# A change to a kernel

A Trainium2 kernel in raw Bass. Each change is traced through the code before it is run; then its result is given, and at the end why.

## The inputs

From the reference program:

~~~python
D_MODEL = 1024
BATCH = 1
SEQ = 512
DEPTH = 1
CHUNK = 64
LEFT_CHUNKS = 8
HEAD_DIM = 64
N_HEADS_A = 8
N_HEADS_B = 8
WIDTH_A = N_HEADS_A * HEAD_DIM
WIDTH_B = N_HEADS_B * HEAD_DIM
MAX_REL = 128
N_REL = 2 * MAX_REL + 1
QUERY_BLOCK = 128
D_FF = 2816
CONV_WIDTH = 3
IN_WIDTH = 3 * WIDTH_A + 3 * WIDTH_B + 2 * D_MODEL
EPS = 1e-6
PLE_DIM = 256
HG_HEADS = 4
HG_DK = 128
HG_DV = 128
HG_KW = HG_HEADS * HG_DK
HG_VW = HG_HEADS * HG_DV
HG_CHUNK = 64
FOX_HEADS = 8
FOX_DH = 64
FOX_W = FOX_HEADS * FOX_DH
FOX_BLOCK = 128
D_FF_2 = ((-(-8 * D_MODEL // 3) + 255) // 256) * 256
OFF_HG_Q = 0
OFF_HG_F = OFF_HG_Q + HG_KW
OFF_HG_I = OFF_HG_F + HG_KW
OFF_HG_G = OFF_HG_I + HG_VW
OFF_FOX_Q = OFF_HG_G + HG_VW
OFF_FOX_K = OFF_FOX_Q + FOX_W
OFF_FOX_V = OFF_FOX_K + FOX_W
OFF_FOX_F = OFF_FOX_V + FOX_W
OFF_GATE = OFF_FOX_F + FOX_HEADS
IN_COLS = OFF_GATE + 2 * D_MODEL
_drawn_inputs = setup_inputs
def setup_inputs(seed=0):
    out = dict(first_inputs(seed))
    for name, value in second_inputs(seed + 1).items():
        if name != "x":
            out[name + "_2"] = value
    return out
def setup_inputs(seed=0):
    import zlib
    import numpy as np
    out = dict(_drawn_inputs(seed))
    spreads = {}
    factors = {'norm1_g': 5.031,
     'q_norm_g': 8.0,
     'k_norm_g': 8.0,
     'rel_bias': 4.553,
     'norm2_g': 3.615,
     'ffn_conv_b': 7.32,
     'norm_mix_g_2': 6.45,
     'hg_lb_logits_2': 8.0,
     'hg_onorm_g_2': 8.0,
     'fox_q_norm_g_2': 21.637,
     'fox_k_norm_g_2': 8.0,
     'norm_ffn_g_2': 18.077,
     'norm_ple_g_2': 64.0,
     'p_2': 2.67,
     'w_ple_gate_2': 3.974,
     'w_ple_proj_2': 2.673}
    for name, (base, spread) in spreads.items():
        noise = np.random.default_rng([zlib.crc32(name.encode()), seed]).standard_normal(out[name].shape)
        drawn = base * np.exp(spread * noise) if base else spread * noise
        out[name] = __import__('jax').numpy.asarray(drawn.astype(out[name].dtype))
    for name, factor in factors.items():
        out[name] = (out[name] * factor).astype(out[name].dtype)
    return out
~~~

## The kernel

This version passes the check below. Parts that the changes do not touch are left out, as marked.

~~~python
import concourse.bass as bass
from concourse import mybir
from contextlib import ExitStack
F32 = mybir.dt.float32
F32R = mybir.dt.float32r
U32 = mybir.dt.uint32
ALU = mybir.AluOpType
ACT = mybir.ActivationFunctionType
AX = mybir.AxisListType
P = 128
S = 512
TB = S // P
D = 1024
DC = D // P
FF = 2816
FC = FF // P
NH = 8
HD = 64
HH = 4
CH = 64
NREL = 257
EPS = 1e-6
NEG = -1e30
SPLIT_SLOTS = 8
RAW_SLOTS = 4
LEVELS = (32, 16, 8, 4, 2, 1)
PAIRS = NH // 2
STEPS = TB * PAIRS
ADDED = DC
LAG = 2
BEHIND = {"qA": 0, "up1": 1, "hf": 2, "up2": 3, "pgate": 4}
class Phase:
    def __init__(self, name, kc, groups):
        self.name, self.kc, self.groups = name, kc, groups
PHASES = [Phase(*a) for a in (
# ... lines 36 to 41 left out
PH = {}
_slot = _group = 0
for _p in PHASES:
    _p.slot0, _p.group0 = _slot, _group
    _slot += _p.kc * _p.groups
    _group += _p.groups
    PH[_p.name] = _p
SLOTS = _slot
OWNER = {name: "adad" for name in ("vA", "vB", "hi", "fv")}
# ... lines 51 to 56 left out
def taken_before(name, g, who):
    total = 0
    for p in PHASES:
        per = OWNER[p.name].count(who)
        if p.name == name:
            return g * per + total if per else total
        total += per * p.groups
    raise KeyError(name)
def previous_group(name, g):
    if g:
        return name, g - 1
    i = PHASES.index(PH[name])
    return (PHASES[i - 1].name, PHASES[i - 1].groups - 1) if i else None
def first_bank(name, g):
    return 4 if (name, g) in (("down1", 0), ("down2", 0), ("pproj", 1)) else 0
def by_tile(name, g):
    if name in ("out1", "out2", "down1", "down2", "pgate") and g == 1:
        return 4
    return 2 if name in ('gateF',) else 1
def make_schedule():
    s = []
    def run(names, plan=(), fill=True):
        behind = {}
        for at, step in plan:
# ... lines 81 to 92 left out
                    elif k == p.kc - 1 and (by_tile(name, g) < 4 or name == "pgate"):
# ... lines 94 to 98 left out
        assert not behind, behind
    def attention(kind, first, last):
        room = [min(i, STEPS - 1) % TB + 5 for i in range(STEPS + LAG + 1)]
        return [(first + sum(room[:i]) * (last - first + 1) // sum(room), ("att", kind, i))
                for i in range(len(room))]
    def head_norms(q, k, first, first_k, every_k):
        tiles = [(at + every * n // 2, x, n) for x, at, every in ((q, first, 3), (k, first_k, every_k)) for n in range(4)]
        return sorted([(at + 2, ("scale", x, n)) for at, x, n in tiles]
                      + [(at, ("square", x, n)) for at, x, n in tiles], key=lambda x: x[0])
    def residual(name, norm, plan=()):
        tile = ("unscaled", "x_square", "x_add")
        run([name + ":0"])
        run([name + ":1"], [(1 + j // 2, (what, norm, j)) for j in range(4) for what in tile] + list(plan))
        for n in range(4):
            s.extend([("take", name, 1, n, n + 1), ("unscaled", norm, 4 + n), ("x_square", norm, 4 + n)])
            if n:
                s.append(("x_add", norm, 3 + n))
        s.append(("x_add", norm, 7))
        s.extend(("fill", name, 1, k) for k in range(PH[name].kc - by_tile(name, 1), PH[name].kc))
# ... lines 118 to 144 left out
    residual("out2", 3)
    s.append(("up", "up2"))
    residual("down2", 4, [(4, ("pT",))])
    run(["pproj", "pgate"], [(1, ("sum", 4)), (4, ("sumsq", 4)), (4, ("rstd", 4)), (6, ("rtok", 4))] + [(7 + j, ("xback", j)) for j in range(8)])
    return s
SCHEDULE = make_schedule()
def transposed(i):
    if not 0 <= i < STEPS:
        return ()
    return (1,) if i % TB < 2 else (0, 1)
def transposed_before(i, unit):
    return sum(len(transposed(j)) for j in range(i)) + transposed(i).index(unit)
def chunks(q):
    return [c for c in (2 * q, 2 * q + 1) if c < 7]
def finished_pair(i):
    j = i - LAG - TB
    return j // TB if j >= 0 and j % TB == 0 and j // TB < PAIRS else None
def bank_uses():
    use, count = {}, [0] * 8
    def take(key, bank):
        use[key] = (bank, count[bank])
        count[bank] += 1
    for x in SCHEDULE:
        if x[0] == "start":
            take(("vec", 0), 7)
            for j in range(4, 8):
                take(("x", j), j)
        elif x[0] == "vec":
            take(x, 5)
        elif x[0] == "sumsq":
            take(("norm", x[1]), 4)
        elif x[0] == "rtok":
            take(x, 5)
        elif x[0] == "up":
            take(("norm", BEHIND[x[1]]), 4)
            for j in range(4, 8):
                use[(x[1], j)] = (j, count[j])
        elif x[0] == "scale":
            take(x, 6)
        elif x == ("foxf", 0):
            take(x, 5)
        elif x[0] == "att":
            kind, i = x[1:]
            if i < STEPS:
                for h in range(2):
                    take(("sc", kind, 2 * i + h), 4 + h)
            pair = finished_pair(i)
            if pair is not None:
                take(("out", kind, pair), 6)
            for unit in transposed(i - LAG):
                take(("pt", kind, i - LAG, unit), 6 + unit)
        elif x[0] == "hg_mm":
            for h in range(HH):
                take(("lev", x[1], h), 4 + h)
        elif x[0] == "hg_kt":
            for h in range(HH):
                take(("kt", h), 4 + h)
        elif x[0] == "hg_state":
            for c in chunks(x[1]):
                take(("st", c), 4 + c % 2)
        elif x[0] == "hg_out":
            if x[1] < TB:
                take(("ho", x[1]), 4 + x[1] % 2)
            if x[1] > 0:
                take(("hot", x[1] - 1), 7)
        elif x[0] == "take" and first_bank(x[1], x[2]) == 4:
            for n in range(4):
                take((x[1], n), 4 + n)
        elif x[0] == "pT":
            take(("pT", 0), 5)
            take(("pT", 1), 6)
        elif x[0] == "xback":
            take(x, 4 + (x[1] + 3) % 4)
    return use
USE = bank_uses()
def square_indices():
    index, n = {}, 0
    for x in SCHEDULE:
        if x[0] == "x_square" and x[2] > 0:
            n += 1
            index[("x_add", *x[1:])] = n
        elif x[0] == "square":
            n += 1
            index[("scale", *x[1:])] = n
    return index
SQUARE = square_indices()
CONSUMER = {n: step for step, n in SQUARE.items()}
SUMMED = [step for step in SQUARE if step[0] != "x_add"]
def two_block_kernel(nc, a, out):
    ctx = ExitStack()
    with ctx:
        KB = 1024
        base = nc.sbuf_base
        base += -base % (2 * KB)
        at = [base]
        def place(name, shape, dt=F32, offset=None):
            n = 4
            for d in shape[1:]:
                n *= d
            if offset is None:
                offset = at[0]
                at[0] += n + (-n % 64)
            return nc.alloc_sbuf_tensor_at(name, shape, dt, offset=offset)
# ... lines 248 to 251 left out
        w_hi = place("w_hi", [P, SPLIT_SLOTS, S], F32R)
        w_lo = place("w_lo", [P, SPLIT_SLOTS, S], F32R)
        ident = place("ident", [P, P])
# ... lines 255 to 275 left out
        rstd = place("rstd", [P, S])
        rtok = place("rtok", [P, 3, TB])
        U = at[0] + (-at[0] % (2 * KB))
        assert U + 112 * KB <= nc.sbuf_usable_end, (U, nc.sbuf_usable_end)
        def u(name, kb, shape, dt=F32):
            return place(name, shape, dt, offset=U + kb * KB)
# ... lines 282 to 300 left out
        after = [u(f"after{i}", 52 + 2 * i, [P, S]) for i in range(2)]
# ... lines 302 to 330 left out
        pproj = u("pproj", 0, [P, 8, S])
        xback = u("xback", 48, [P, 8, S])
        otok = u("otok", 32, [P, 8, S])
        ps = [ctx.enter_context(nc.psum_tensor(f"bank{i}", [P, S], F32)) for i in range(8)]
        bias_dram = nc.dram_tensor("bias_ext", (NH, 640), F32, kind="Internal").ap()
        c_dram = nc.dram_tensor("c_neg", (NH, S), F32, kind="Internal").ap()
        def sem(name):
            return ctx.enter_context(nc.semaphore(name))
        raw_full = [sem(f"raw_full{i}") for i in range(RAW_SLOTS)]
        hi_full, lo_full = sem("hi_full"), sem("lo_full")
        slot_used = sem("slot_used")
        tile_done = sem("tile_done")
        taken = {"a": sem("taken_act"), "d": sem("taken_dve")}
# ... lines 344 to 360 left out
        x_mean, rstd_ready = sem("x_mean"), sem("rstd_ready")
# ... lines 362 to 366 left out
        A = {kind: {n: sem(f"{n}{kind}") for n in (
# ... lines 368 to 370 left out
        mix_ready, mixhi_ready, mixlo_ready = sem("mix_ready"), sem("mixhi_ready"), sem("mixlo_ready")
        up_sem = {n: {k: sem(f"{n}_{k}") for k in (
            "scaled", "first", "conv1", "conv2", "silu", "prod", "hi", "lo")} for n in ("up1", "up2")}
        hgs = {n: sem(f"hg_{n}") for n in (
            "lb", "lb_exp", "fg", "log", "diff", "exp", "Q", "K", "lev_done", "zero", "eb",
            "el", "kt_done", "u_done", "state", "o_done", "o_sq", "o_ms", "o_rs", "o_tok",
            "ot_done", "y", "yhi", "ylo", "scale", "kd")}
        ff = {n: sem(f"fox_{n}") for n in (
            "w_hi", "w_lo", "mm", "x", "l", "c", "saved", "rows")}
        p_full, p_done, p_hi, p_lo = (sem(n) for n in ("p_full", "p_done", "p_hi", "p_lo"))
        xback_done, xback_ready = sem("xback_done"), sem("xback_ready")
        out_ready, out_full = sem("out_ready"), sem("out_full")
        def gate(name, j):
            return sig[name][j // 4][:, j % 4, :]
        def of_level(lev, t):
            if lev == 6:
                return t
            m = LEVELS[lev]
            return t.rearrange("p (n w) -> p n w", w=2 * m)[:, :, m:]
        def in_query_order(n, bank, rows):
            blocks = lambda t: t.rearrange("p (b t) -> p b t", t=P)
            return blocks(qk1["qA"][:, n, :])[:, :, ::-1], blocks(bank), blocks(rows)
        def row_scale(name, n):
            norm = {"vA": 0, "vB": 0, "hi": 1, "fv": 1, "pgate": 2}[name]
            return rtok[:, norm, n:n + 1]
        def row_scale_ready(e, name):
            e.wait_ge(rtok_ready, {"vA": 1, "vB": 1, "hi": 2, "fv": 2, "pgate": 3}[name])
        def kinds(kind):
            return {"B": ("qB", "kB", "vB", yB), "A": ("qA", "kA", "vA", yA), "F": ("fq", "fk", "fv", yF)}[kind]
        def slots_used(e, name, g, k):
            p = PH[name]
            if k == p.kc - 1:
                e.wait_ge(tile_done, (g + (p.group0 + 1)) * 4)
            else:
                before = p.slot0 - p.group0
                e.wait_ge(slot_used, g * (p.kc - 1) + (before + k + 1))
        def tile_ready(e, name, g, n):
            e.wait_ge(tile_done, g * 4 + (PH[name].group0 * 4 + n + 1))
        def tile_taken(e, name, g, n):
            who = OWNER[name][n]
            e.wait_ge(taken[who], taken_before(name, g, who) + (OWNER[name][:n + 1].count(who)))
        def bank_wait(e, key):
            b, n = USE[key]
            if n:
                e.wait_ge(bank_free[b], n)
            return ps[b]
# ... lines 417 to 441 left out
        def _(e):
# ... lines 443 to 465 left out
            def load(name, g, k, s):
                pos = (PH[name].slot0 + (g * PH[name].kc if isinstance(g, int) else 0) + k)
                if not (isinstance(g, int) and pos < RAW_SLOTS):
                    e.wait_ge(hi_full, s - (RAW_SLOTS - 1))
                    e.wait_ge(lo_full, s - (RAW_SLOTS - 1))
                pos %= RAW_SLOTS
                parts = source(name, k, g)
                for cols, src in parts:
                    dst = w_raw[:, pos, cols]
                    if name == "up1":
                        dst = dst.rearrange("p (t c) -> p t c", t=2)
                    e.dma_start(dst, src).then_inc(raw_full[pos], 32 // len(parts))
            for i, p in enumerate(PHASES):
                if p.name in ("up1", "up2"):
# ... lines 480 to 487 left out
                                for _ in range(5):
                                    next(small, None)
                if p.name == "vA":
                    e.wait_ge(rb_ready, 1)
                    e.dma_start(bias_dram, rb_ext[:, :]).then_inc(scratch_full, 16)
                    e.wait_ge(scratch_full, 16)
                    e.dma_start(bias_mask[:, :, :], bass.AP(bias_dram.tensor, 0, [[1, P], [640, NH], [1, S]])).then_inc(bias_full, 16)
                if p.name == "up2":
                    e.wait_ge(up_sem["up2"]["scaled"], 4)
                    e.dma_start(ptok[:, :, :], a["p_2"][0, 0].rearrange("(t p) c -> p t c", p=P)).then_inc(p_full, 16)
            for j in range(8):
                half, tb = j // TB, j % TB
                e.wait_ge(out_ready, j + 1)
                e.dma_start(out[0, tb * P:(tb + 1) * P, half * 512:(half + 1) * 512], otok[:, j, :]).then_inc(out_full, 16)
            e.wait_ge(out_full, 2 * TB * 16)
        @block.gpsimd
        def _(e):
            seq = [0]
            def link(ins):
                seq[0] += 1
                ins.then_inc(pool_seq, 1)
                e.wait_ge(pool_seq, seq[0])
            def lo(pos, s):
                e.wait_ge(hi_full, s + 1)
                e.tensor_tensor(w_lo[:, pos % SPLIT_SLOTS, :], w_raw[:, pos % RAW_SLOTS, :],
                                w_hi[:, pos % SPLIT_SLOTS, :].bitcast(F32), ALU.subtract).then_inc(lo_full, 1)
            link(e.memset(ident[:, :], 0.0))
            link(e.affine_select(out=ident[:, :], in_=ident[:, :], compare_op=ALU.not_equal, fill=1.0,
# ... lines 516 to 523 left out
            for x in SCHEDULE:
# ... lines 525 to 557 left out
                elif x[0] == "hg_decay":
                    e.wait_ge(x_ready, 3 * DC)
                    e.memset(hK[:, :, :], 0.0).then_inc(hgs["zero"], 1)
                elif x[0] == "hg_qk":
# ... lines 562 to 568 left out
        def tokens_of(t, kind):
            v = t.rearrange("p (b t) -> p b t", t=P)
            return v[:, :, ::-1] if kind == "A" else v
        def ring_free(e, kind, i):
            if i >= LAG:
                e.wait_ge(A[kind]["tr_done"], transposed_before(i - LAG, transposed(i - LAG)[-1]) + 1)
# ... lines 575 to 624 left out
        def conv_col(tap, tile, half):
            return bass.ds(tile + (53 + 44 * tap + FC * half), 1) if not isinstance(tile, int) else \
                slice(53 + 44 * tap + FC * half + tile, 54 + 44 * tap + FC * half + tile)
# ... lines 628 to 663 left out
        def up_groups(e, p, group):
            group(0, 0)
            group(1, 1)
            with e.Fori(1, p.groups // 2) as it:
                group(it * 2, 0)
                group(it * 2 + 1, 1)
            group(p.groups - 1, 0)
        @block.scalar
        def _(e):
            seq = [0]
            def link(ins):
                seq[0] += 1
                ins.then_inc(act_seq, 1)
                e.wait_ge(act_seq, seq[0])
            def hi(pos, s, name=None, g=None, k=None):
                r = pos % RAW_SLOTS
                e.wait_ge(raw_full[r], (s - pos) * (32 // RAW_SLOTS) + 32 * (pos // RAW_SLOTS + 1))
                if name:
                    slots_used(e, name, g, k)
                e.activation(w_hi[:, pos % SPLIT_SLOTS, :], w_raw[:, r, :], ACT.Copy).then_inc(hi_full, 1)
            table = [None]
            def uses(name):
                if table[0] != name:
                    e.preload_act_table_set(name + "_and_others")
                table[0] = name
            sq_n = [0]
            def squares_used(n):
                step = CONSUMER[n]
                if step[0] == "x_add":
                    e.wait_ge(added, step[2] + ADDED * (step[1] - 1) + 1)
                else:
                    e.wait_ge(sq_used, SUMMED.index(step) + 1)
            def square(src):
                n = sq_n[0]
                sq_n[0] += 1
                if n >= 2:
                    squares_used(n - 1)
                e.activation(sq_ring[n % 2][:, :], src, ACT.Square).then_inc(sq_ready, 1)
            def first_square(tb):
                e.wait_ge(x_full[tb], 16)
                e.activation(x_squares[:, tb, :], xtok[:, tb, :], ACT.Square, accum_out=xstat[:, tb:tb + 1]).then_inc(x_sums, 1)
            def first_copied(j):
                e.wait_ge(xt_done, j + 1)
                link(e.activation(xT[:, j, :], ps[j][:, :], ACT.Copy))
                e.nop().then_inc(x_odd, 1)
            def first_unscaled(j):
                if j not in (1, 3):
                    e.wait_ge(x_rest, (0, 2, 4, 5, 6, 7).index(j) + 1)
                e.activation(h_hi[:, j, :], xT[:, j, :], ACT.Copy, scale=vec[:, j:j + 1]).then_inc(uhi_ready, 1)
            def sum_first(norm):
                e.wait_ge(added, ADDED * norm)
                e.activation(sum_hi[:, :], sq_sum[:, :], ACT.Copy).then_inc(sum_hi_ready, 1)
            def root(norm):
                uses("natural_log_exp")
                e.wait_ge(x_mean, norm + 1)
                link(e.activation(work[3][:, :], ps[4][:, :], ACT.Ln, bias=EPS))
                e.nop().then_inc(bank_free[4], 1)
                e.activation(rstd[:, :], work[3][:, :], ACT.Exp, scale=-0.5).then_inc(rstd_ready, 1)
            for x in SCHEDULE:
                what = x[0]
# ... lines 724 to 748 left out
                elif what == "x_square":
                    _, norm, j = x
                    e.wait_ge(x_ready, norm * DC + j + 1)
                    if j == 0:
                        e.activation(sq_sum[:, :], xT[:, j, :], ACT.Square).then_inc(added, 1)
                    else:
                        square(xT[:, j, :])
                elif what == "unscaled":
                    _, norm, j = x
                    e.wait_ge(x_ready, norm * DC + j + 1)
                    e.activation(h_hi[:, j, :], xT[:, j, :], ACT.Copy,
                                 scale=vec[:, 8 * norm + j:8 * norm + j + 1]).then_inc(uhi_ready, 1)
                elif what == "sum":
                    sum_first(x[1])
                elif what == "rstd":
                    root(x[1])
                elif what == "curve":
                    _, name, g = x
                    uses("silu" if name in ("hq", "hg") else "sigmoid")
                    tile_taken(e, name, g, 3)
                    t = {"hf": hk, "hq": hq, "hg": hgate}[name] if name in ("hf", "hq", "hg") else sig[name][g]
                    e.activation(t[:, :, :], t[:, :, :], ACT.Silu if name in ("hq", "hg") else ACT.Sigmoid).then_inc(curved[name], 1)
                elif what == "take":
                    _, name, g, first, end = x
                    if name == "pgate":
                        uses("sigmoid")
                    if name in ("vA", "vB", "hi", "fv", "pgate"):
                        row_scale_ready(e, name)
                    for n in range(first, end):
                        if OWNER[name][n] != "a":
                            continue
                        tile_ready(e, name, g, n)
                        bank = ps[first_bank(name, g) + n][:, :]
                        if name in vtok:
                            e.activation(vtok[name][:, n, :], bank, ACT.Copy, scale=row_scale(name, n)).then_inc(taken["a"], 1)
                        elif name == "pgate":
                            e.activation(gate(name, 4 * g + n), bank, ACT.Sigmoid, scale=row_scale(name, n)).then_inc(taken["a"], 1)
                        elif name == "pproj":
                            link(e.activation(pproj[:, 4 * g + n, :], bank, ACT.Copy))
                            e.nop().then_inc(taken["a"], 1)
                            if first_bank(name, g) == 4:
                                e.nop().then_inc(bank_free[4 + n], 1)
                    if name in ("branchB", "branchF"):
                        for n in range(4):
                            j = 4 * g + n
                            e.wait_ge(mix_ready, (DC if name == "branchF" else 0) + j + 1)
                            e.activation(mixed["1" if name == "branchB" else "2"][0][:, j, :], gate("gateB" if name == "branchB" else "gateF", j), ACT.Copy).then_inc(mixhi_ready, 1)
                elif what == "square":
                    tile_taken(e, x[1], 0, x[2])
# ... lines 798 to 801 left out
                elif what == "scale":
# ... lines 803 to 812 left out
                    e.nop().then_inc(bank_free[b], 1)
                    e.activation(t[:, :], t[:, :], ACT.Exp, scale=-0.5).then_inc(qkrs_ready, 1)
                elif what == "att":
                    uses("sigmoid" if x[1] == "B" else "natural_log_exp")
# ... lines 817 to 820 left out
                elif what == "foxw":
                    e.wait_ge(small_full, 32)
                    e.activation(wf_hi[:, :, :], wf_raw[:, :, :], ACT.Copy).then_inc(ff["w_hi"], 1)
                elif x == ("foxf", 1):
                    uses("natural_log_exp")
# ... lines 826 to 858 left out
                elif what == "hg_out":
                    if x[1] < TB:
# ... lines 861 to 868 left out
                        link(e.activation(hstat[:, pr, 1, :], hstat[:, pr, 0, :], ACT.Ln, bias=EPS, scale=1.0 / P))
                        e.activation(hstat[:, pr, 2, :], hstat[:, pr, 1, :], ACT.Exp, scale=-0.5).then_inc(hgs["o_rs"], 1)
                    if x[1] > 0:
                        pr = x[1] - 1
                        e.wait_ge(hgs["y"], pr + 1)
                        e.activation(yH[0][:, :, pr * P:(pr + 1) * P], work[2 + pr % 2][:, :].rearrange("p (h t) -> p h t", h=HH),
                                     ACT.Copy).then_inc(hgs["yhi"], 1)
                elif what == "pT":
                    for c in range(2):
                        b, use = USE[("pT", c)]
                        e.wait_ge(p_done, c + 1)
                        e.activation(pT_hi[:, c, :], ps[b][:, :], ACT.Copy).then_inc(p_hi, 1)
        def take_dve(e, name, g, first, end, link):
            if name == "pgate":
                for n in range(4):
                    j = 4 * g + n
                    tile_taken(e, "pgate", g, n)
                    tile_taken(e, "pproj", g, n)
                    e.wait_ge(xback_ready, j + 1)
                    link(e.tensor_tensor(otok[:, j, :], pproj[:, j, :], gate("pgate", j), ALU.mult))
                    e.tensor_tensor(otok[:, j, :], otok[:, j, :], xback[:, j, :], ALU.add).then_inc(out_ready, 1)
                return
            for n in range(first, end):
                if OWNER[name][n] != "d":
                    continue
                tile_ready(e, name, g, n)
                j = 4 * g + n
                bank = ps[first_bank(name, g) + n][:, :]
                if name in ("qA", "kA", "qB", "kB"):
                    e.wait_ge(rstd_ready, 1)
                elif name in ("hf", "hq", "hg", "fq", "fk"):
                    e.wait_ge(rstd_ready, 3)
                if name == "qA":
                    o, i_, r_ = in_query_order(n, bank, rstd[:, :])
                    e.tensor_tensor(o, i_, r_, ALU.mult).then_inc(taken["d"], 1)
                elif name == "qB":
                    e.scalar_tensor_tensor(out=qk1[name][:, n, :], in0=bank, scalar=HD ** -0.5, in1=rstd[:, :],
                                           op0=ALU.mult, op1=ALU.mult).then_inc(taken["d"], 1)
                elif name in ("kA", "kB", "fq", "fk"):
                    e.tensor_tensor(qk1[name][:, n, :], bank, rstd[:, :], ALU.mult).then_inc(taken["d"], 1)
                elif name in ("hf", "hq", "hg"):
                    t = {"hf": hk, "hq": hq, "hg": hgate}[name]
                    e.tensor_tensor(t[:, n, :], bank, rstd[:, :], ALU.mult).then_inc(taken["d"], 1)
                elif name in sig:
                    e.tensor_tensor(gate(name, j), bank, rstd[:, :], ALU.mult).then_inc(taken["d"], 1)
                elif name in vtok:
                    row_scale_ready(e, name)
                    e.tensor_scalar(vtok[name][:, n, :], bank, row_scale(name, n), None, ALU.mult).then_inc(taken["d"], 1)
                elif name == "pproj":
                    link(e.tensor_copy(pproj[:, j, :], bank))
                    e.nop().then_inc(taken["d"], 1)
                    if first_bank(name, g) == 4:
                        e.nop().then_inc(bank_free[4 + n], 1)
                elif name in ("branchA", "branchH"):
                    t = gate("gate" + name[-1], j)
                    e.wait_ge(curved["gate" + name[-1]], g + 1)
                    e.tensor_tensor(t, ps[n][:, :], t, ALU.mult).then_inc(taken["d"], 1)
                elif name in ("branchB", "branchF"):
                    second = "gateB" if name == "branchB" else "gateF"
                    t = gate(second, j)
                    e.wait_ge(curved[second], g + 1)
                    e.tensor_tensor(t, ps[n][:, :], t, ALU.mult).then_inc(taken["d"], 1)
                elif name in ("out1", "out2", "down1", "down2"):
                    k = {"out1": 1, "down1": 2, "out2": 3, "down2": 4}[name]
                    e.tensor_tensor(xT[:, j, :], bank, xT[:, j, :], ALU.add).then_inc(x_ready, 1)
                    e.wait_ge(x_ready, k * DC + j + 1)
                    e.nop().then_inc(taken["d"], 1)
                    if first_bank(name, g) == 4:
                        e.nop().then_inc(bank_free[4 + n], 1)
            if name in ("branchB", "branchF"):
                first, second = ("gateA", "gateB") if name == "branchB" else ("gateH", "gateF")
                for n in range(4):
                    t = gate(second, 4 * g + n)
                    e.wait_ge(taken["d"], taken_before(name, g, "d") + n + 1)
                    e.tensor_tensor(t, t, gate(first, 4 * g + n), ALU.add).then_inc(mix_ready, 1)
                for n in range(4):
                    j = 4 * g + n
                    e.wait_ge(mixhi_ready, (DC if name == "branchF" else 0) + j + 1)
                    m_hi, m_lo = mixed["1" if name == "branchB" else "2"]
                    e.tensor_tensor(m_lo[:, j, :], gate("gateB" if name == "branchB" else "gateF", j),
                                    m_hi[:, j, :].bitcast(F32), ALU.subtract).then_inc(mixlo_ready, 1)
        def outputs_rest(e, kind, pair, link):
            a_ = A[kind]
            e.wait_ge(a_["yhi"], pair + 1)
            b, use = USE[("out", kind, pair)]
            y = kinds(kind)[3]
            link(e.tensor_tensor(tokens_of(y[1][:, pair, :], kind), ps[b][:, :].rearrange("p (b t) -> p b t", t=P),
                                 tokens_of(y[0][:, pair, :], kind).bitcast(F32), ALU.subtract))
            e.nop().then_inc(bank_free[b], 1)
            e.nop().then_inc(a_["ylo"], 1)
# ... lines 959 to 1109 left out
                    e.tensor_tensor(hQ[:, :, :], hq[:, :, :], hE[:, :, :], ALU.mult).then_inc(hgs["scale"], 1)
                elif x[1] == 2:
                    e.tensor_copy(decay[:, :, :].rearrange("p h c -> p (h c)")[:, :, None], last(hE)).then_inc(hgs["scale"], 1)
                else:
                    e.wait_ge(hgs["el"], 1)
                    e.tensor_tensor(hK[:, :, :], hK[:, :, :], hk[:, :, :], ALU.mult).then_inc(hgs["scale"], 1)
# ... lines 1116 to 1158 left out
            def link(ins):
                seq[0] += 1
                ins.then_inc(dve_seq, 1)
                e.wait_ge(dve_seq, seq[0])
            def first_copied(j):
                e.wait_ge(xt_done, j + 1)
                link(e.tensor_copy(xT[:, j, :], ps[j][:, :]))
                e.nop().then_inc(x_rest, 1)
                if j >= 4:
                    e.nop().then_inc(bank_free[j], 1)
            def first_lo(j):
                e.wait_ge(uhi_ready, j + 1)
                e.scalar_tensor_tensor(out=h_lo[:, j, :], in0=xT[:, j, :], scalar=vec[:, j:j + 1],
                                       in1=h_hi[:, j, :].bitcast(F32), op0=ALU.mult, op1=ALU.subtract).then_inc(ulo_ready, 1)
            def sum_rest(norm):
                e.wait_ge(sum_hi_ready, norm)
                e.tensor_tensor(sum_lo[:, :], sq_sum[:, :], sum_hi[:, :].bitcast(F32), ALU.subtract).then_inc(sum_lo_ready, 1)
# ... lines 1176 to 1263 left out
                    e.tensor_tensor(wf_lo[:, :, :], wf_raw[:, :, :], wf_hi[:, :, :].bitcast(F32), ALU.subtract).then_inc(ff["w_lo"], 1)
# ... lines 1265 to 1295 left out
        def att_pe(e, kind, i):
            a_ = A[kind]
            qn, kn, vn, _ = kinds(kind)
            if i < STEPS:
# ... lines 1300 to 1308 left out
                n = (qb + 1) * P
                banks = [bank_wait(e, ("sc", kind, 2 * i + h)) for h in range(2)]
                for h in range(2):
                    r = slice(64 * h, 64 * h + 64)
                    e.matmul(banks[h][:, 0:n], qk1[qn][r, pair, qb * P:n], qk1[kn][r, pair, 0:n],
                             start=True, stop=True).then_inc(a_["sc_done"], 1)
            pair = finished_pair(i)
            if pair is not None:
                bank = bank_wait(e, ("out", kind, pair))
                if pair == 0:
                    tile_taken(e, vn, 0, 2)
# ... lines 1320 to 1331 left out
            for unit in transposed(j):
                bank = bank_wait(e, ("pt", kind, j, unit))
                blocks = j % TB + 1
                heads = (unit,) if blocks > 2 else (0, 1)
# ... lines 1336 to 1342 left out
        def _(e):
            def operand(name, k):
                if name.startswith("branch"):
                    y = {"B": yB, "A": yA, "H": yH, "F": yF}[name[-1]]
                    return y[0][:, k, :], y[1][:, k, :]
                if name.startswith("down"):
                    return g_hi[:, k, :], g_lo[:, k, :]
                if name == "pproj":
                    return pT_hi[:, k, :], pT_lo[:, k, :]
                x_hi, x_lo = mixed[name[-1]] if name.startswith("out") else (h_hi, h_lo)
                return x_hi[:, k, :], x_lo[:, k, :]
            def mean_square(norm):
                bank = bank_wait(e, ("norm", norm))
                e.wait_ge(sum_lo_ready, norm + 1)
                e.matmul(bank[:, :], mean_d[:, :], sum_hi[:, :], start=True, stop=False)
                e.matmul(bank[:, :], mean_d[:, :], sum_lo[:, :], start=False, stop=True).then_inc(x_mean, 1)
            def activations_ready(name, g, k):
                if not isinstance(g, int) or g:
                    return
                if name in BEHIND:
                    e.wait_ge(ulo_ready, BEHIND[name] * DC + k + 1)
                elif name in ("out1", "out2"):
                    e.wait_ge(mixlo_ready, (DC if name == "out2" else 0) + k + 1)
                elif name.startswith("down") and k % 2 == 0:
                    e.wait_ge(up_sem["up" + name[-1]]["lo"], k + 2)
                elif name == "branchH" and k == 0:
                    e.wait_ge(hgs["ylo"], TB)
                elif name.startswith("branch") and name != "branchH":
                    e.wait_ge(A[name[-1]]["ylo"], k + 1)
                elif name == "pproj" and k == 0:
                    e.wait_ge(p_lo, 1)
            def tile_products(name, g, k, banks, n):
                p = PH[name]
                pos = (p.slot0 + (g * p.kc if isinstance(g, int) else 0) + k) % SPLIT_SLOTS
                x_hi, x_lo = operand(name, k)
                c = slice(n * P, (n + 1) * P)
                if name in ("vB", "vA", "fv", "hi", "pproj", "pgate"):
                    ops = [(x_hi[:, c], w_lo[:, pos, :]), (x_lo[:, c], w_hi[:, pos, :]), (x_hi[:, c], w_hi[:, pos, :])]
                else:
                    ops = [(w_lo[:, pos, c], x_hi), (w_hi[:, pos, c], x_lo), (w_hi[:, pos, c], x_hi)]
                for i, (l, r) in enumerate(ops):
                    mm = e.matmul(ps[banks + n][:, :], l, r, start=k == 0 and i == 0, stop=k == p.kc - 1 and i == 2)
                return mm
            def slot(name, g, k, banks, bank_check):
                p = PH[name]
                last = by_tile(name, g)
                first = p.kc - last
                if k > first:
                    return
                for kk in range(k, p.kc) if k == first else [k]:
                    activations_ready(name, g, kk)
                    e.wait_ge(lo_full, g * p.kc + (p.slot0 + kk + 1))
                for n in range(4):
                    if k == 0:
                        bank_check(n)
                    for kk in range(k, p.kc) if k == first else [k]:
                        mm = tile_products(name, g, kk, banks, n)
                        if n == 3 and kk < p.kc - 1:
                            mm.then_inc(slot_used, 1)
                    if k == first:
                        mm.then_inc(tile_done, 1)
            for x in SCHEDULE:
                what = x[0]
                if what == "start":
                    e.wait_ge(const_dve, 1)
                    for i in range(8):
                        e.matmul(ps[0][:, 0:P], mean_d[:, :].bitcast(F32), mean_d[:, :].bitcast(F32), start=True, stop=True)
                    e.wait_ge(const_ready, 1)
                    def turned(j, tb):
                        mm = e.transpose(ps[j][:, tb * P:(tb + 1) * P], xtok[:, tb, j * P:(j + 1) * P], ident[:, :])
                        if tb == TB - 1:
                            mm.then_inc(xt_done, 1)
                    for tb in range(TB):
# ... lines 1416 to 1418 left out
                        if tb == 0:
                            e.wait_ge(gain_full, 16)
                            e.transpose(ps[7][:, 0:8], vrows[0:8, 0, :], ident[0:8, 0:8]).then_inc(vec_done, 1)
                        if tb == 1:
                            bank_wait(e, ("x", 7))
                            turned(7, 0)
                        if tb:
                            turned(7, tb)
                    e.wait_ge(const_dve, 2)
                elif what == "vec":
                    bank = bank_wait(e, x)
                    e.wait_ge(vec_full, 16 * 14)
                    for i, n, c in ((0, 53, 0), (1, 88, 53), (2, 88, 141)):
                        mm = e.transpose(bank[:, c:c + n], vrows[0:n, i, :], ident[0:n, 0:n])
                    mm.then_inc(vec_done, 1)
                elif what == "sumsq":
                    mean_square(x[1])
                elif what == "rtok":
                    bank = bank_wait(e, x)
                    e.wait_ge(rstd_ready, x[1] + 1)
                    for tb in range(TB):
                        mm = e.matmul(bank[:, tb:tb + 1], rstd[:, tb * P:(tb + 1) * P], ident[:, 0:1], start=True, stop=True)
                    mm.then_inc(rtok_done, 1)
                elif what == "slot":
                    _, name, g, k = x
                    def check(n):
                        prev = previous_group(name, g)
                        if prev is None:
                            if n % 2:
                                e.wait_ge(x_odd, n // 2 + 1)
                            else:
                                e.wait_ge(x_rest, n // 2 + 1)
                        elif first_bank(name, g) == 4:
                            bank_wait(e, (name, n))
                            if prev[0] in ("up1", "up2"):
                                tile_taken(e, prev[0], prev[1] - 1, n)
# ... lines 1455 to 1464 left out
                        def check(n):
                            if isinstance(g, int) and g == 0:
                                tile_taken(e, *previous_group(name, 0), n)
                            elif isinstance(g, int) and g == 1:
                                b, use = USE[(name, 4 + n)]
                                e.wait_ge(bank_free[b], use)
                            else:
                                tile_taken(e, name, g - 2, n)
# ... lines 1473 to 1477 left out
                elif what == "scale":
                    bank = bank_wait(e, x)
                    e.wait_ge(sq_lo_ready, SUMMED.index(x) + 1)
                    n = SQUARE[x] - 1
                    e.matmul(bank[:, :], mean_h[:, :], sq_hi[n % 2][:, :], start=True, stop=False)
                    e.matmul(bank[:, :], mean_h[:, :], sq_lo[n % 2][:, :], start=False, stop=True).then_inc(sq_used, 1)
                elif what == "att":
                    att_pe(e, x[1], x[2])
                elif x == ("foxf", 0):
                    bank = bank_wait(e, x)
                    e.wait_ge(ff["w_lo"], 1)
                    for k in range(DC):
                        for i, (l, r) in enumerate(((wf_lo, h_hi), (wf_hi, h_lo), (wf_hi, h_hi))):
                            mm = e.matmul(bank[0:NH, :], l[:, k, :], r[:, k, :], start=k == 0 and i == 0, stop=k == DC - 1 and i == 2)
                    mm.then_inc(ff["mm"], 1)
                elif what == "hg_mm":
# ... lines 1494 to 1498 left out
                    for h in range(HH):
                        bank = bank_wait(e, ("lev", lev, h))
                        for pr in range(TB):
                            c = slice(pr * P, (pr + 1) * P)
                            mm = e.matmul(of_level(lev, bank[:, c]), k_[:, h, c], of_level(lev, q_[:, h, c]), start=True, stop=True)
                        mm.then_inc(hgs["lev_done"], 1)
                elif what == "hg_kt":
                    e.wait_ge(hgs["scale"], 3)
                    for h in range(HH):
                        bank = bank_wait(e, ("kt", h))
# ... lines 1509 to 1564 left out
_INS = ['x', 'norm1_g', 'w_in', 'q_norm_g', 'k_norm_g', 'rel_bias', 'w_branch_a', 'w_branch_b', 'w_out',
# ... lines 1566 to 1569 left out
def kernel(**inputs):
# ... lines 1571 to 1575 left out
    for name in _INS:
        v = np.ascontiguousarray(inputs[name])
        arrays[f"in_{name}"] = v
        aps[name] = nc.dram_tensor(f"in_{name}", v.shape, mybir.dt.from_np(v.dtype), kind="ExternalInput").ap()
    out = nc.dram_tensor("out_x", (1, S, D), F32, kind="ExternalOutput").ap()
# ... lines 1581 to 1584 left out
~~~

## The check

Each version is built for the chip and then run in the instruction-level simulator with its race detector on. The run must end, and the outputs must be finite and agree with the reference within bounds. A version can fail by a data race, a semaphore race, a deadlock, NaN or inf, wrong values, a read of memory that it has not written, or a refusal by the build. The simulator fills memory that was never written with NaN and refuses most reads of bytes that still belong to an earlier tile.

## Change 1, to the kernel above

~~~diff
--- before.py
+++ after.py
@@ -154,6 +154,7 @@
     return (1,) if i % TB < 2 else (0, 1)
 def transposed_before(i, unit):
     return sum(len(transposed(j)) for j in range(i)) + transposed(i).index(unit)
+PIECES = (slice(0, S // 2), slice(S // 2, S))
 def chunks(q):
     return [c for c in (2 * q, 2 * q + 1) if c < 7]
 def finished_pair(i):
@@ -215,6 +216,8 @@
             take(("pT", 1), 6)
         elif x[0] == "xback":
             take(x, 4 + (x[1] + 3) % 4)
+        elif x == ("slot", "pgate", 1, 0):
+            take("last", 7)
     return use
 USE = bank_uses()
 def square_indices():
@@ -380,6 +383,7 @@
         p_full, p_done, p_hi, p_lo = (sem(n) for n in ("p_full", "p_done", "p_hi", "p_lo"))
         xback_done, xback_ready = sem("xback_done"), sem("xback_ready")
         out_ready, out_full = sem("out_ready"), sem("out_full")
+        piece_done, piece_taken = sem("piece_done"), sem("piece_taken")
         def gate(name, j):
             return sig[name][j // 4][:, j % 4, :]
         def of_level(lev, t):
@@ -497,9 +501,10 @@
                     e.dma_start(ptok[:, :, :], a["p_2"][0, 0].rearrange("(t p) c -> p t c", p=P)).then_inc(p_full, 16)
             for j in range(8):
                 half, tb = j // TB, j % TB
-                e.wait_ge(out_ready, j + 1)
-                e.dma_start(out[0, tb * P:(tb + 1) * P, half * 512:(half + 1) * 512], otok[:, j, :]).then_inc(out_full, 16)
-            e.wait_ge(out_full, 2 * TB * 16)
+                for i, c in enumerate(PIECES if j == 7 else (slice(0, S),)):
+                    e.wait_ge(out_ready, j + i + 1)
+                    e.dma_start(out[0, tb * P:(tb + 1) * P, half * 512 + c.start:half * 512 + c.stop], otok[:, j, c]).then_inc(out_full, 16)
+            e.wait_ge(out_full, (2 * TB + 1) * 16)
         @block.gpsimd
         def _(e):
             seq = [0]
@@ -777,6 +782,12 @@
                     for n in range(first, end):
                         if OWNER[name][n] != "a":
                             continue
+                        if (name, g, n) == ("pgate", 1, 3):
+                            e.wait_ge(piece_done, 1)
+                            e.activation(gate(name, 7)[:, PIECES[0]], ps[3][:, 0:S // 2], ACT.Sigmoid, scale=row_scale(name, n)).then_inc(piece_taken, 1)
+                            tile_ready(e, name, g, n)
+                            e.activation(gate(name, 7)[:, PIECES[1]], ps[7][:, 0:S // 2], ACT.Sigmoid, scale=row_scale(name, n)).then_inc(taken["a"], 1)
+                            continue
                         tile_ready(e, name, g, n)
                         bank = ps[first_bank(name, g) + n][:, :]
                         if name in vtok:
@@ -882,11 +893,15 @@
             if name == "pgate":
                 for n in range(4):
                     j = 4 * g + n
-                    tile_taken(e, "pgate", g, n)
                     tile_taken(e, "pproj", g, n)
                     e.wait_ge(xback_ready, j + 1)
-                    link(e.tensor_tensor(otok[:, j, :], pproj[:, j, :], gate("pgate", j), ALU.mult))
-                    e.tensor_tensor(otok[:, j, :], otok[:, j, :], xback[:, j, :], ALU.add).then_inc(out_ready, 1)
+                    for i, c in enumerate(PIECES if j == 7 else (slice(0, S),)):
+                        if j == 7 and i == 0:
+                            e.wait_ge(piece_taken, 1)
+                        else:
+                            tile_taken(e, "pgate", g, n)
+                        link(e.tensor_tensor(otok[:, j, c], pproj[:, j, c], gate("pgate", j)[:, c], ALU.mult))
+                        e.tensor_tensor(otok[:, j, c], otok[:, j, c], xback[:, j, c], ALU.add).then_inc(out_ready, 1)
                 return
             for n in range(first, end):
                 if OWNER[name][n] != "d":
@@ -1371,6 +1386,15 @@
                     e.wait_ge(A[name[-1]]["ylo"], k + 1)
                 elif name == "pproj" and k == 0:
                     e.wait_ge(p_lo, 1)
+            def piece_products(k, i):
+                pos = (PH["pgate"].slot0 + PH["pgate"].kc + k) % SPLIT_SLOTS
+                x_hi, x_lo = operand("pgate", k)
+                t = slice(3 * P, 4 * P)
+                if k == 0 and i == 1:
+                    bank_wait(e, "last")
+                for m, (l, r) in enumerate(((x_hi, w_lo), (x_lo, w_hi), (x_hi, w_hi))):
+                    mm = e.matmul(ps[3 + 4 * i][:, 0:S // 2], l[:, t], r[:, pos, PIECES[i]], start=k == 0 and m == 0, stop=k == DC - 1 and m == 2)
+                return mm
             def tile_products(name, g, k, banks, n):
                 p = PH[name]
                 pos = (p.slot0 + (g * p.kc if isinstance(g, int) else 0) + k) % SPLIT_SLOTS
@@ -1395,6 +1419,14 @@
                 for n in range(4):
                     if k == 0:
                         bank_check(n)
+                    if (name, g, n) == ("pgate", 1, 3):
+                        for i in range(2):
+                            for kk in range(k, p.kc) if k == first else [k]:
+                                mm = piece_products(kk, i)
+                            if k == first and i == 0:
+                                mm.then_inc(piece_done, 1)
+                        mm.then_inc(tile_done if k == first else slot_used, 1)
+                        continue
                     for kk in range(k, p.kc) if k == first else [k]:
                         mm = tile_products(name, g, kk, banks, n)
                         if n == 3 and kk < p.kc - 1:
@@ -1437,7 +1469,9 @@
                     bank = bank_wait(e, x)
                     e.wait_ge(rstd_ready, x[1] + 1)
                     for tb in range(TB):
-                        mm = e.matmul(bank[:, tb:tb + 1], rstd[:, tb * P:(tb + 1) * P], ident[:, 0:1], start=True, stop=True)
+                        r = slice(32 * tb, 32 * tb + 32)
+                        mm = e.matmul(bank[:, tb:tb + 1], rstd[r, tb * P:(tb + 1) * P], ident[r, 32 * tb:32 * tb + 1],
+                                      start=True, stop=True, skip_group_check=True)
                     mm.then_inc(rtok_done, 1)
                 elif what == "slot":
                     _, name, g, k = x
~~~

### Trace

**1. The hunks, in order.**
- `PIECES`: column slices 0:256 and 256:512.
- `bank_uses`: a new key `"last"` on PSUM bank 7, taken at `("slot", "pgate", 1, 0)`.
- New semaphores `piece_done` and `piece_taken`.
- Output loop: tile 7 is stored by two DMAs; it touches `out_ready`, `out_full` and `otok[:, 7, c]`.
- ScalarE take of pgate group 1, tile 3: two sigmoids, from `ps[3][:, 0:256]` and `ps[7][:, 0:256]`.
- `take_dve`: tile 7 in two pieces; `tile_taken(e, "pgate", g, n)` moves inside the loop.
- `piece_products`: matmuls into `ps[3]` and `ps[7]`.
- `slot`: a branch for that tile; it increments `piece_done`, `tile_done` and `slot_used`.
- `rtok`: four matmuls with K = 32 at partitions `32 * tb`, into one bank, with `skip_group_check=True`.

**2. Output counts.** VectorE increments `out_ready` once for each of j = 0..6 (values 1..7) and twice for j = 7 (8 and 9). The store waits `j + i + 1`: 1 at j = 0, 4 at j = 3, then 8 and 9 at j = 7. For j = 7, half = 1 and tb = 3, so the columns are 512:768 and 768:1024 of rows 384:512. Nine DMAs of 16 give 144 = `(2 * TB + 1) * 16`. The counts agree.

**3. The PE branch in `slot`.** `by_tile("pgate", 1)` is 4. The operand is `h_hi`/`h_lo`, and `stop=k == DC - 1` assumes kc = 8; the PHASES entry is left out. That gives `first` = 4.
- k = 0..3: pieces 0 and 1 of chunk k are issued, and the last matmul takes `slot_used`, one per k as before.
- k = 4: kk runs 4..7 for piece 0, `piece_done` goes to 1, then 4..7 for piece 1, and `tile_done` takes its fourth increment of the group.

`pos` is `slot0 + kc + k`, which equals `slot0 + g * kc + k` at g = 1. The shapes are `l[:, t]` [128, 128], `r[:, pos, PIECES[i]]` [128, 256] and output [128, 256]. The two accumulation groups interleave but sit in banks 3 and 7, so `start=` on one does not clear the written-bits of the other.

**4. Are `slot_used` increments lost?** The old code incremented for kk = 4, 5, 6 at n = 3, and `continue` now skips those three. `slots_used` waits `g * (p.kc - 1) + (before + k + 1)`. pgate is last in the schedule's final `run`, so only a refill of the slots of group 1, k = 4..6 would wait on these values. The final `run` is called with `fill` at its default, and its body is left out. No weight slot follows the last group to be loaded into those positions, so no printed wait reaches the missing values.

**5. Bank 7 handover.** `xback` j uses bank `4 + (j + 3) % 4`: j = 0 gives 7, j = 1 gives 4, j = 4 gives 7, j = 7 gives 6. The plan puts xback 4 at position 11. `bank_wait(e, "last")` waits on `bank_free[7]` for the count of all uses before `("slot", "pgate", 1, 0)`. If xback 4 came after that slot, it would wait for a release of `"last"` that no line gives. If pproj has 2 chunks (PLE_DIM 256 = 2 × 128) in 2 groups, positions 0..3 are pproj, 4..11 are pgate group 0, and position 12 is pgate group 1, k = 0. Whether step 11 precedes that slot and who releases bank 7 are decided in lines left out. Nothing printed shows a cycle.

**6. ScalarE reads.** `e.wait_ge(piece_done, 1)` precedes the read of `ps[3][:, 0:256]`. The increment is on the last matmul of piece 0, and afterwards the PE writes only bank 7. `tile_ready` precedes the read of `ps[7][:, 0:256]`; the Trainium skill, "TensorE: Matmul & The Clock Gate", states that matmuls start and end in program order, so the increment on the last one covers the group. Both reads cover exactly the columns written. `taken["a"]` still gets one increment for the tile. The branch follows the `OWNER[name][n] != "a"` test, and `take_dve` never takes a pgate bank, so ScalarE owns all four tiles.

**7. VectorE reads.** Piece 0 waits `piece_taken >= 1` and reads `gate("pgate", 7)[:, 0:256]`, while ScalarE may be writing 256:512, which are disjoint bytes. Piece 1 waits `tile_taken`. The waits on pproj and `xback_ready` stay ahead of both. `link` orders the multiply before the add. The first store reads `otok[:, 7, 0:256]` while VectorE writes 256:512, again without overlap.

**8. `rtok` values and legality.** For tb = 0, 1, 3: `r` is 0:32, 32:64, 96:128; `rstd[r, ...]` is [32, 128]; `ident[r, 32 * tb]` has its one in the first row of the slice. The output column tb therefore receives `rstd[32 * tb, tb * 128 + m]`. `rstd` comes from a matmul with `mean_d` over all partitions, so every partition would hold the same value if `mean_d` is uniform; its definition is left out. Both operands start at the same partition, and the TensorE page allows tile rows 0, 32, 64 and 96.

**9. `rtok` bank access.** The old four matmuls all spanned K = 128, one row group. Now `bank` is `ps[5]` for all four (`take(x, 5)`), the outputs are `bank[:, 0:1]` to `bank[:, 3:4]` on all 128 partitions, and the row tiles are 0, 32, 64, 96. Does anything separate them? The loop holds no wait; only the last matmul carries `then_inc(rtok_done, 1)`. Program order of start and end does not prevent overlap, since matmuls in distinct row groups run concurrently, a few nanoseconds apart. The Trainium skill, "PSUM — Partial Sum Buffer", states that different row tiles may not access one bank at the same time, that software must synchronise them, and that such writes to one bank and quadrant raise the collision error or give silently wrong sums at one or two columns. Disjoint columns do not help. `skip_group_check=True` adds no wait to the stream, and what it turns off is not shown. Four unsynchronised row-tile writes land in bank 5: a PSUM bank conflict.

**10. Weighing.** The conflict of step 9 follows from printed lines alone, holds on every schedule, and arises at the first `rtok` step, whose result vA and vB need in the first block, long before any pgate code. The open points of steps 4 and 5 lie at the end of the kernel and rest on unseen lines. A refusal of the partition-96 operand or of the new keyword is possible but not shown. The forecast is a data race on bank 5 between the `rtok` matmuls; a pass would need the detector to treat same-queue matmuls of different row tiles as ordered.

Verdict before the run: it fails with a data race (chance of passing: 33 in 100).

### Result

The version failed with a data race.

~~~text
PsumBankConflict: PSUM bank conflict (core 0): PE WRITE(bank5) and the earlier PE WRITE(bank5) both use PSUM bank 5, partitions 0-31, and nothing orders them: the earlier instruction is PE instruction #167 and engine PE is only synchronized with PE instructions through #154. PSUM collision: two Tensor Engine matmuls from different row tiles (stationary operands at SBUF partitions 0 and 32, tiling mode 32x128) write the same PSUM bank quadrant (partitions 0-127 and 0-127) without ordering. The PE array runs different row tiles of one tiling mode concurrently; on trn2 this is NRT error 1004 (PSUM_COLLISION) at 4 or more fp32 columns per matmul and silently wrong sums at 1-2 columns.
Prior Instruction I-8144 :  PE Matmult wait:S[rstd_ready]>=1 out=[dt.float32@bank5_set:[[512, 128], [1, 1]]] in=[dt.float32@ident_55_set:[[128, 32], [1, 1]], dt.float32@rstd_76_set:[[512, 32], [1, 128]]] start_tensor_calc=True stop_tensor_calc=True tile_size=(32, 128) tile_position=(0, 0) 
Current Instruction I-8145 :  PE Matmult out=[dt.float32@bank5_set+1:[[512, 128], [1, 1]]] in=[dt.float32@ident_55_set+4128:[[128, 32], [1, 1]], dt.float32@rstd_76_set+16512:[[512, 32], [1, 128]]] start_tensor_calc=True stop_tensor_calc=True tile_size=(32, 128) tile_position=(32, 0) 
~~~

## Trying a fix

Step 9 found it: I-8144 (tb = 0, tile_position (0, 0)) and I-8145 (tb = 1, (32, 0)) write bank5 unordered. One row tile for all four matmuls supplies queue order at K = 32, and `ident[0:32, 0:1]` still selects row 0 of `rstd`, as before the change.

~~~diff
--- before.py
+++ after.py
@@ -1470,7 +1470,6 @@
                     e.wait_ge(rstd_ready, x[1] + 1)
                     for tb in range(TB):
-                        r = slice(32 * tb, 32 * tb + 32)
-                        mm = e.matmul(bank[:, tb:tb + 1], rstd[r, tb * P:(tb + 1) * P], ident[r, 32 * tb:32 * tb + 1],
-                                      start=True, stop=True, skip_group_check=True)
+                        mm = e.matmul(bank[:, tb:tb + 1], rstd[0:32, tb * P:(tb + 1) * P], ident[0:32, 0:1],
+                                      start=True, stop=True)
                     mm.then_inc(rtok_done, 1)
                 elif what == "slot":
~~~

All four matmuls now start at partition 0, so their bank 5 writes follow queue order, and their values match the original. Dropping `skip_group_check` restores a check that the same output pattern passed before. The main risk is a fault hidden behind this one: the order of `xback` 4 and `"last"` on bank 7, or the missing `slot_used` increments. Their likely chunk counts show no cycle, so a pass is probable. Chance of passing: 88 in 100.

The patched version passed the check.

The pass shows that, in the simulator, four matmuls on rows 0:32 of `rstd` and `ident` can share bank 5 without a wait. The patch cures the fault: with one row tile, queue order suffices. It keeps K = 32 but gives up the spread over four row tiles. Dropping `skip_group_check` was not tested alone, the "likely chunk counts" were a guess at left-out lines, and the patched version was not run on a chip.

## Why change 1 failed

The deciding rule is in the Trainium skill, "PSUM — Partial Sum Buffer": different row tiles must not access one bank at once, and software has to synchronise them. Before the change each `rtok` matmul spanned all 128 rows, so the four formed one row tile; that protected them without a wait. A chip would be harmed too: with one column per matmul, the page and the message both give silently wrong sums (not run on a chip).

The trace in hindsight. Step 9 decided it, and its conclusion holds. One clause of it is wrong: the old K = 128 matmuls span all four 32-row groups, so "one row group" should read one row tile. Step 3 assumed kc = 8, step 4 leaned on the left-out `run`, step 5 on guessed pproj positions and the unseen release of bank 7, and step 8 on an unseen `mean_d`. The patched version keeps every pgate hunk, so in the simulator the doubts of steps 4 and 5 produce no hang. The failing version reached the simulator, so the build accepted the partition-96 operand and the keyword. The patched version reads rows 0:32 and selects only row 0 of `rstd` through `ident[0:32, 0:1]`, so the values claimed in step 8 for rows 32, 64 and 96 stay unchecked.

To carry over. When a matmul's contraction is cut to slices of the partitions that fall in different row tiles of one tiling mode, the matmuls can run concurrently; check that each writes its own PSUM bank or quadrant or that a wait or an explicit drain separates them, since disjoint columns of one bank do not suffice.
